# A change to a kernel

A Trainium2 kernel in raw Bass. Each change is traced through the code before it is run; then its result is given, and at the end why.

## The inputs

From the reference program:

~~~python
D_MODEL = 1024
BATCH = 1
SEQ = 256
DEPTH = 2
CHUNK = 64
Q_BLOCK = 128
N_HEADS = 4
HEAD_DIM = 128
BRANCH_W = N_HEADS * HEAD_DIM
RET_DK = HEAD_DIM
RET_DV = HEAD_DIM
GLA_DK = HEAD_DIM // 2
GLA_DV = HEAD_DIM
GLA_LOWRANK = 16
GLA_TAU = 16.0
FOX_D = HEAD_DIM
N_BRANCH = 3
D_FF = 2816
CONV_W = 3
ROPE_BASE = 10000.0
EPS = 1e-6
IN_SPLITS = (
    N_HEADS * RET_DK, N_HEADS * RET_DK, N_HEADS * RET_DV, N_HEADS * RET_DV,
    N_HEADS * GLA_DK, N_HEADS * GLA_DK, N_HEADS * GLA_DV, GLA_LOWRANK, N_HEADS * GLA_DV,
    N_HEADS * FOX_D, N_HEADS * FOX_D, N_HEADS * FOX_D, N_HEADS,
)
IN_W = sum(IN_SPLITS)
F32 = jnp.float32
D_PLE = 256
N_EVEN = (DEPTH + 1) // 2
N_ODD = DEPTH // 2
A_HEADS = 8
A_KV_HEADS = 2
A_GROUP = A_HEADS // A_KV_HEADS
A_HEAD_DIM = 64
A_WIDTH = A_HEADS * A_HEAD_DIM
A_KV_WIDTH = A_KV_HEADS * A_HEAD_DIM
A_WINDOW = 128
A_PREV_CHUNKS = A_WINDOW // CHUNK
B_WIDTH = 512
B_BLOCKS = 8
B_BLOCK = B_WIDTH // B_BLOCKS
B_CONV = 4
RG_C = 8.0
def setup_inputs(seed=0):
    out = dict(first_inputs(seed))
    for name, value in second_inputs(seed + 1).items():
        if name != "x":
            out[name + "_2"] = value
    return out
def setup_inputs(seed=0):
    import zlib
    import numpy as np
    out = dict(_drawn_inputs(seed))
    spreads = {}
    factors = {'norm1_g': 6.695,
     'norm2_g': 7.818,
     'b_gla_a': 8.0,
     'b_fox_f': 8.0,
     'ret_norm_g': 8.0,
     'gla_norm_g': 8.0,
     'q_norm_g': 8.0,
     'k_norm_g': 8.0,
     'b_mg': 8.0,
     'b_conv': 8.0,
     'ple_bg_2': 8.0,
     'a_sinks_2': 8.0,
     'b_conv_b_2': 4.963,
     'b_ba_2': 64.0,
     'b_bx_2': 49.691,
     'c_norm_g_2': 25.766}
    for name, (base, spread) in spreads.items():
        noise = np.random.default_rng([zlib.crc32(name.encode()), seed]).standard_normal(out[name].shape)
        drawn = base * np.exp(spread * noise) if base else spread * noise
        out[name] = jnp.asarray(drawn.astype(out[name].dtype))
    for name, factor in factors.items():
        out[name] = (out[name] * factor).astype(out[name].dtype)
    return out
~~~

## The kernel

This version passes the check below. Parts that the changes do not touch are left out, as marked.

~~~python
import itertools
import math
from contextlib import ExitStack
import numpy as np
import concourse.bass as bass
from concourse import mybir
P = 128
T = 256
D = 1024
KD = D // P
DEPTH = 2
FF = 2816
KF = FF // P
HEADS = 4
CH = 64
# ... lines 16 to 20 left out
A_HEADS = 8
C_HEADS = 8
LEVELS = 7
# ... lines 24 to 99 left out
def vector_columns():
# ... lines 101 to 107 left out
    sizes += [("sinks", A_HEADS), ("b_conv_w", 16), ("b_conv_b", 4), ("b_ba", 4), ("b_bx", 4),
              ("b_lam", 4), ("c_conv_w", 4 * 24), ("c_a_log", 1), ("c_dt", 1), ("c_g", 1)]
# ... lines 110 to 117 left out
TABA = [("bias", A_HEADS * T)]
TABC = [("causal_t", P), ("strict", P), ("level", LEVELS * P), ("sel_c", C_HEADS * P)]
# ... lines 120 to 137 left out
        key = key if isinstance(key, tuple) else (key,)
# ... lines 139 to 144 left out
    def wait_ge(self, *a):
        return self
    def then_inc(self, *a):
        return self
    def matmul(self, *a, **k):
        return self
# ... lines 151 to 197 left out
def weave(main, filler, finished):
    for _ in main:
        finished.add(next(filler, None))
def until(filler, finished, name):
    while name not in finished:
        step = next(filler, "end")
        if step == "end":
            break
        finished.add(step)
def beside(*chains):
    for steps in itertools.zip_longest(*chains):
        yield
def slower(chain, n):
    for i in itertools.count():
        step = next(chain, "end") if i % n == 0 else None
        if step == "end":
# ... lines 214 to 219 stand in the diff
    until(filler, finished, "cv2")
    weave(front(0, "start"), filler, finished)
    weave(front(0, "levels"), slower(filler, 2), finished)
    until(filler, finished, "cv6")
    weave(beside(states(0), front(1, "norm"), ), slower(filler, 4), finished)
# ... lines 225 to 231 stand in the diff
FILL_ONE = [("small", 0, None), ("rk", 0, None), ("rk", 2, "rk"), ("rv", "tokens", "rv"), ("rg", 0, None),
            ("rg", 2, "rg"), ("gq", 0, "gq"), ("gk", 0, "gk"), ("gv", "tokens", "gv"), ("gg", 0, None),
            ("gg", 2, "gg"), ("fq", 0, None), ("fq", 2, "fq"), ("fk", 0, None), ("fk", 2, "fk"),
            ("fv", "tokens", "fv")]
BLOCKS_C = [("cq", 0), ("cq", 2)] + [(name, m0 + m) for name, m0 in (("ck", 0), ("cv", 0), ("cq", 4), ("ck", 4), ("cv", 4),
# ... lines 237 to 244 left out
def build(nc, ins, out_ap, stages):
# ... lines 246 to 298 left out
    with ctx:
# ... lines 300 to 304 left out
        M = Signal(semaphore("products_done"))
        HI = Signal(semaphore("weights_rounded"))
        LO = Signal(semaphore("weights_remaindered"))
        S = Signal(semaphore("scalar_results"))
        V = Signal(semaphore("vector_results"))
# ... lines 310 to 325 left out
        col = sb("col", [P, 64])
# ... lines 327 to 342 left out
        def vcol(name, i=0, n=1, rows=P):
            a, _ = vec_at[name]
            return vec[0:rows, a + i:a + i + n]
        eps_col, ln_eps_col, one_col, ln_eps4_col = (col[:, i:i + 1] for i in range(60, 64))
# ... lines 347 to 356 left out
        norm.y0, norm.rows = ar.get(TT, D), ar.get(2, D)
        norm.diag = norm.rows[:, 1, :].rearrange("p (a b) -> p a b", a=KD)
        norm.grow = norm.rows[:, 0, :]
# ... lines 360 to 384 left out
        one.rows, one.rows2, one.small = ar.get(T), ar.get(T), ar.get(64)
# ... lines 386 to 397 left out
        ab.bias = heads_of(ar.get(widths(TABA)), A_HEADS)
# ... lines 399 to 402 left out
        ab.S, ab.E, ab.small, ab.sc = ar.get(2048), ar.get(2048), ar.get(64), ar.get(8, 384)
        ab.val = heads_of(ab.S[:, 0:1024])
        cc = Views()
        ar = Area(work)
        cc.tab, cc.at = ar.get(widths(TABC)), columns(TABC)
        cc.q, cc.k, cc.v = (ar.get(8, T) for _ in range(3))
        cc.rows, cc.cols = ar.get(4, T), ar.get(TT, 24)
        cc.buf = [ar.get(10 * 512) for _ in range(2)]
        cc.z_part = ar.get(T)
        spare = cc.buf[1]
        cc.pad = [spare[:, i * 518:(i + 1) * 518].rearrange("p (a t) -> p a t", a=2) for i in range(2)]
        cc.con = [spare[:, 1036 + i * 512:1548 + i * 512].rearrange("p (a t) -> p a t", a=2) for i in range(2)]
        cc.ekd, cc.ones = spare[0:8, 2060:2060 + T], spare[0:8, 2060 + T:2060 + T + P]
        cc.beta, cc.gsum, cc.eg, cc.gneg = (cc.rows[0:8, i, :] for i in range(4))
        cc.egc, cc.bec, cc.ekc = ([cc.cols[:, t, 8 * i:8 * i + 8] for t in range(TT)] for i in range(3))
        def CC(name):
            a, w = cc.at[name]
# ... lines 420 to 425 stand in the diff
            v.vt, v.U, v.X, v.Xt, v.T1 = (heads_of(cc.buf[half][:, at + i * 512:at + (i + 1) * 512]) for i in range(5))
            v.kb = v.um0 = v.st = v.X
            v.dec = v.um = v.T1
            v.kt = v.qg = v.U
            v.att = heads_of(cc.v[:, 4 * half + 2 * t:4 * half + 2 * t + 2, :].rearrange("p a t -> p (a t)"))
            v.h0, v.hs, v.tk = 4 * half, slice(4 * half, 4 * half + 4), slice(t * P, (t + 1) * P)
            return v
        chains = {(half, t): chain_views(half, t) for half in range(2) for t in range(TT)}
        cc.sq = [[heads_of(cc.buf[half][:, i * 1024:(i + 1) * 1024]) for i in range(2)] for half in range(2)]
        cc.rs = [cc.buf[half][:, 2048:2048 + T] for half in range(2)]
        HEAD_NORM = {}
# ... lines 437 to 444 left out
        for sec, l, n in (("start", 0, 1), ("wo0", 0, 2), ("down0", 1, 1), ("wo1", 1, 2)):
            gain_of[sec], shift_of[sec] = col[:, 8 * n:8 * n + 8], mods[l][:, 24 * n - 24:24 * n - 16]
# ... lines 447 to 449 left out
        for sec, (l, i) in LN_SITES.items():
            gain_of[sec], shift_of[sec] = vcol(f"ln_g{l}{i}", 0, KD), vcol(f"ln_b{l}{i}", 0, KD)
# ... lines 452 to 458 left out
        def tensor(pe):
            users, seen = [None] * 8, [-1]
            pools, turn = {"all": range(8), "fill": range(3), "chain": range(3, 8), "rows": range(4), "end": range(4, 8)}, {}
            def take(key, signal, *freed, at=None, pool="all"):
                i = pools[pool][turn.get(pool, 0) % len(pools[pool])] if at is None else at
                turn[pool] = turn.get(pool, 0) + (at is None)
                if users[i] is not None:
                    pe.wait_ge(*users[i][0][users[i][1]])
                users[i], bank_of[key] = (signal, freed), i
                return psum[i]
# ... lines 469 to 485 left out
            def project(sec, pair, nk, ms, signal, *freed, operand=None):
                ms = list(ms)
                for i in range(0, len(ms), 2):
                    t = take((sec, ms[i]), signal, *freed, ms[i])
# ... lines 490 to 495 left out
            def project_early(sec, pair, signals, operand):
                ts = [take((sec, 2 * i), *signals[i]) for i in range(2)]
# ... lines 498 to 503 left out
            def project_tokens(sec, pair, n):
                ts = [take((sec, t), S, sec, t) for t in range(TT)]
# ... lines 506 to 527 left out
            def row_steps(sec, pair, nk, operand, pool="all"):
                acc = {(t, n): take(("acc", sec, t, n), V, "x", sec, t, n, pool=pool) for t in range(TT) for n in range(2)}
# ... lines 530 to 560 left out
            def turn_tokens(sec, t, n, banks, src):
                for k in range(4 * n, 4 * n + 4):
                    mm = pe.transpose(halves(banks[k // 2])[:, k % 2, t * P:(t + 1) * P], src[:, t, k * P:(k + 1) * P],
                                      B("ident"))
                    if k % 2:
                        mm.then_inc(*M("turned", sec, t, k // 2))
            def site(sec, between=None):
                plain = sec in ("down1", "pg0")
                banks = [take(("turn", sec, i), V, "h" if plain else "y32", sec, 2 * i + 1) for i in range(4)]
# ... lines 570 to 575 left out
            def gate_rows(sec):
                pe.wait_ge(*V["diag", sec])
                for n in range(2):
                    t = take(("grow", sec, n), S, "grow", sec, n)
                    for j in range(4):
                        mm = pe.matmul(t[:, j * P:(j + 1) * P], B("ones"), norm.diag[:, 4 * n + j, :], start=True,
                                       stop=True)
                    mm.then_inc(*M("grow", sec, n))
            def head_norm(tag, pool="all"):
                x, tmp, rows, sel = HEAD_NORM[tag]
                yield
                t = take(("hn_sum", tag), S, "hn_root", tag, pool=pool)
                pe.wait_ge(*S["hn_sq", tag])
                for h in range(4):
                    mm = pe.matmul(t[0:4, 0:T], B("pick")[:, 8 - h:12 - h], tmp[:, h, :], start=h == 0, stop=h == 3)
                mm.then_inc(*M("hn_sum", tag))
                yield
            def spread(tag, h, pool="all"):
                x, tmp, rows, sel = HEAD_NORM[tag]
                t = take(("hn", tag, h), V, "hn", tag, h, pool=pool)
                pe.wait_ge(*V["hn_rows", tag])
                for j in range(2):
                    mm = pe.matmul(halves(t)[:, j, :], sel[0:4, h + j, :], rows[0:4, 0:T], start=True, stop=True)
                mm.then_inc(*M("hn", tag, h))
            def values(tag, heads, vals, sc, signal, *freed):
                for h in range(heads):
                    if h % 2 == 0:
                        t = take((tag, h), signal, *freed, h)
                    o = halves(t)[:, h % 2, :]
                    pe.matmul(o, vals(h, 0), sc[:, h, 0:T], start=True, stop=False)
                    mm = pe.matmul(o[:, P:T], vals(h, 1), sc[:, h, T:T + P], start=False, stop=True)
                    if h % 2 == 1:
                        mm.then_inc(*M(tag, h - 1))
            def softmax_scores(tag, heads, it, score):
                width, per = P * (it + 1), 4 if it == 0 else 2
                for h0 in range(0, heads, per):
                    t = take((tag, "s", it, h0), V, tag, "s", it, h0)
                    v = t[:, :].rearrange("p (h w) -> p h w", h=per)
                    for h in range(h0, h0 + per):
                        mm = score(h, v[:, h - h0, :], width)
                    mm.then_inc(*M(tag, "s", it, h0))
                    yield
            def softmax_turned(tag, heads, it, E):
# ... lines 619 to 623 left out
                for i in range(0, len(pieces), 4):
                    t = take((tag, "t", it, i), S, tag, "t", it, i)
                    for n, (h, jt) in enumerate(pieces[i:i + 4]):
                        mm = pe.transpose(t[:, n * P:(n + 1) * P], Ev[:, h, jt * P:(jt + 1) * P], B("ident"))
                    mm.then_inc(*M(tag, "t", it, i))
# ... lines 629 to 669 left out
            def gla(l):
                t = take(("gla_z", l), V, "gla_z", l)
                pe.wait_ge(*S[f"small{l}", 0])
                for j in range(2):
                    mm = pe.matmul(halves(t)[:, j, :], one.wa2[32:48, j * P:(j + 1) * P], one.rows[32:48, :],
                                   start=True, stop=True)
                mm.then_inc(*M("gla_z", l))
# ... lines 677 to 679 left out
                for h in range(4):
                    j, lo = h // 2, (h % 2) * 64
                    t = take(("gla_s", l, h), V, "gla_s", l, h)
                    for n in range(4):
                        q = one.gq[lo:lo + 64, j, n * CH:(n + 1) * CH]
                        mm = pe.matmul(t[:, n * CH:(n + 1) * CH], one.kw[n][lo:lo + 64, j, 0:P], q, start=True,
                                       stop=True)
                        if n >= 2:
                            c = T + (n - 2) * CH
                            mm = pe.matmul(t[:, c:c + CH], one.kw[n][lo:lo + 64, j, P:T], q, start=True, stop=True)
                    mm.then_inc(*M("gla_s", l, h))
# ... lines 691 to 700 left out
            def fox(l):
# ... lines 702 to 709 left out
                for it in range(TT):
                    def score(h, o, width, it=it):
                        for c in range(0, width, P):
# ... lines 713 to 716 left out
                            mm = pe.matmul(o[:, w], cum[:, it * P:(it + 1) * P], one.sel[0:4, h, :], start=False,
                                           stop=True)
                        return mm
# ... lines 720 to 729 left out
            def mixer_one(l):
                project_early(f"rq{l}", h_pair, [(S, f"rq{l}", 0), (S, f"rq{l}", 2)], lambda k: V["h", "down0" if l else "start", k])
                finished, filler = set(), filling_one(l)
                until(filler, finished, "rv")
                weave(retention(l), filler, finished)
                until(filler, finished, "gg")
                weave(gla(l), filler, finished)
                until(filler, finished, "all")
                filler = filling_gates(l)
                weave(fox(l), filler, finished)
                until(filler, finished, "all")
# ... lines 741 to 760 left out
            def block(at, freed):
                sec, m = at
                t = take((sec, m), *freed)
# ... lines 764 to 775 left out
            def mixer_ab():
# ... lines 777 to 791 left out
                def recurrence():
# ... lines 793 to 798 left out
                    for w0, name in ((0, "ga"), (4, "gi")):
                        for j in range(0, 4, 2):
                            t = take((name, j), S, name, j)
                            for i in range(2):
                                mm = pe.matmul(halves(t)[:, i, :], ab.wg[:, w0 + j + i, :], ab.cv[:, j + i, :],
                                               start=True, stop=True)
                            mm.then_inc(*M(name, j))
# ... lines 806 to 809 left out
                weave(attention(), filler, finished)
                until(filler, finished, "all")
                rows_product("abo", g_pair, KD, lambda k: V["ya", k // 2 * 2] if k < 4 else V["yb", (k - 4) // 2 * 2])
                site("abo")
            def mixer_c():
                def filling():
                    for i, (name, m) in enumerate(BLOCKS_C):
                        if i < 2:
                            continue
                        t = take((name, m), S, "c_z" if name == "cz" else "c_pad", name, m, pool="fill")
# ... lines 820 to 831 left out
                def decays():
                    yield
                    yield
                    t = take("c_cols", S, "c_cols", pool="chain")
                    pe.wait_ge(*S["c_ekd"])
                    for i in range(TT):
                        for n, src in enumerate((cc.eg, cc.beta, cc.ekd)):
                            c = 24 * i + 8 * n
                            mm = pe.transpose(t[:, c:c + 8], src[:, i * P:(i + 1) * P], B("ident")[0:8, 0:8])
                    mm.then_inc(*M("c_cols"))
                    pe.wait_ge(s_tab, TABLES["c"])
                    yield
                def four(key, fn, *freed, pool="chain"):
                    t = take(key, *freed, pool=pool)
                    for j in range(4):
                        mm = fn(j, t[:, j * P:(j + 1) * P])
                    mm.then_inc(*M(*key))
                def mm_of(lhsT, rhs):
                    return lambda j, o: pe.matmul(o, lhsT(j), rhs(j), start=True, stop=True)
                def turn_of(src):
                    return lambda j, o: pe.transpose(o, src(j), B("ident"))
                def front(half, part_of):
                    h0 = 4 * half
                    if part_of == "norm":
                        yield
                        t = take(("qk_sum", half), S, "qk_root", half, pool="chain")
                        for i, name in enumerate(("cq", "ck")):
                            pe.wait_ge(*S["qk_sq", half, name])
                            for h in range(4):
                                r = 4 * i + h
                                mm = pe.matmul(t[0:8, 0:T], B("pick")[:, 8 - r:16 - r], cc.sq[half][i][:, h, :],
                                               start=r == 0, stop=r == 7)
                        mm.then_inc(*M("qk_sum", half))
                        yield
                        pe.wait_ge(*V["qk_rows", half])
                        for i, name in enumerate(("cq", "ck")):
                            for j in range(0, 4, 2):
                                t = take(("qk", half, name, j), V, "qk", half, name, j, pool="chain")
                                for n in range(2):
                                    mm = pe.matmul(halves(t)[:, n, :], cc.sel[0:8, 4 * i + j + n, :], cc.rs[half][0:8, :],
                                                   start=True, stop=True)
                                mm.then_inc(*M("qk", half, name, j))
                        yield
                    elif part_of == "start":
                        for t in range(TT):
                            c, v = (half, t), chains[half, t]
                            pe.wait_ge(*S["c_conv", "cv", h0 + 2])
                            four(("c_vt", c), turn_of(lambda j: cc.v[:, h0 + j, v.tk]), S, "c_vt", c)
                            four(("c_kb", c), mm_of(lambda j: cc.sel[0:8, h0 + j, :], lambda j: cc.beta[:, v.tk]), V, "c_kb", c)
# ... lines 881 to 884 left out
                            four(("c_diff", c), diff, V, "c_dec", c)
                            yield
                        for t in range(TT):
                            c, v = (half, t), chains[half, t]
                            pe.wait_ge(*V["c_kb", c])
                            four(("c_att", c), mm_of(lambda j: cc.k[:, h0 + j, v.tk], lambda j: cc.q[:, h0 + j, v.tk]),
                                 V, "c_att", c)
                            four(("c_u", c), mm_of(lambda j: cc.k[:, h0 + j, v.tk], lambda j: v.kb[:, j, :]), V, "c_u", c)
                            yield
                    else:
                        for t in range(TT):
                            c, v = (half, t), chains[half, t]
                            pe.wait_ge(*V["c_xt", c, 0])
                            four(("c_X", c), turn_of(lambda j: v.Xt[:, j, :]), S, "c_X", c)
                        yield
                        for n in range(1, LEVELS):
                            for t in range(TT):
                                c, v = (half, t), chains[half, t]
                                pe.wait_ge(*V["c_um", c, n])
                                if n == 1:
                                    pe.wait_ge(*S["c_X", c])
                                four(("c_T", c, n), mm_of(lambda j: v.um[:, j, :], lambda j: v.X[:, j, :]), S, "c_T", c, n)
                            yield
                            for t in range(TT):
# ... lines 909 to 919 stand in the diff
                    c, d = (half, 0), (half, 1)
                    pe.wait_ge(*V["c_xt", c, LEVELS - 1])
                    four(("c_n", c), mm_of(lambda j: v.Xt[:, j, :], lambda j: v.vt[:, j, :]), S, "c_n", c)
                    four(("c_kt", half), turn_of(lambda j: cc.k[:, h0 + j, v.tk]), S, "c_kt", half)
                    four(("c_qg", half), mm_of(lambda j: cc.sel[0:8, h0 + j, :], lambda j: cc.eg[:, w.tk]), V, "c_qg", half)
                    yield
                    pe.wait_ge(*S["c_kt", half])
                    four(("c_st", half), mm_of(lambda j: v.kt[:, j, :], lambda j: v.vt[:, j, :]), S, "c_st", half)
                    pe.wait_ge(*S["c_n", c])
                    four(("c_o", c), mm_of(lambda j: v.T1[:, j, :], lambda j: v.att[:, j, :]), S, "c_o", c)
                    yield
                    pe.wait_ge(*S["c_st", half])
                    four(("c_ks", half), mm_of(lambda j: cc.k[:, h0 + j, w.tk], lambda j: v.st[:, j, :]), V, "c_ks", half)
                    yield
                    pe.wait_ge(*V["c_v", half])
                    four(("c_n", d), mm_of(lambda j: w.Xt[:, j, :], lambda j: w.vt[:, j, :]), S, "c_n", d)
                    yield
                    pe.wait_ge(*S["c_n", d])
                    def both(j, o):
                        pe.matmul(o, v.st[:, j, :], w.qg[:, j, :], start=True, stop=False)
                        return pe.matmul(o, w.T1[:, j, :], w.att[:, j, :], start=False, stop=True)
                    four(("c_o", d), both, S, "c_o", d)
                    yield
                def out(half):
                    pool = "end" if half else "chain"
# ... lines 945 to 951 stand in the diff
                    pass
                site("cwo")
            def p_projection(l):
                g = [group_at(f"pp{l}", k) for k in range(2)]
                pe.wait_ge(*V["h", "p", l])
                pe.wait_ge(*LO[g[1]])
                seen[0] = g[1]
                for t in range(TT):
                    for n in range(2):
                        out = take(("pp", l, t, n), S, "pv", l, t, n, at=bank_of["acc", f"f2d{l}", t, n])
# ... lines 962 to 974 left out
            def per_layer(l):
# ... lines 976 to 978 left out
                for t in range(TT):
                    for n in range(2):
                        acc[t, n] = take(("acc", sec, t, n), S, "sg", sec, t, n)
# ... lines 982 to 1024 left out
        def scalar(act):
            cut, before = [0], []
            def go(out, in_, f, *key, bias=0.0, scale=1.0):
                act.wait_ge(*S.newest())
                act.activation(out, in_, f, bias=bias, scale=scale).then_inc(*S(*key))
# ... lines 1030 to 1039 left out
            def whole(key):
                return psum[bank_of[key]][:, :]
# ... lines 1042 to 1052 left out
            def tokens_out(sec, out, n):
                for t in range(TT):
                    act.wait_ge(*W[sec, t])
                    go(out[:, t, 0:n], whole((sec, t))[:, 0:n], ACT.Copy, sec, t)
            def evacuate(sec, m):
# ... lines 1058 to 1065 left out
                elif name == "small":
                    act.wait_ge(*W[sec, m])
                    go(one.rows[0:48, :], whole((sec, m))[0:48, 0:T], ACT.Copy, sec, m)
                elif name == "mg":
# ... lines 1070 to 1072 left out
                    for j in range(2):
                        go(one.gates[:, m + j, :], halves((sec, m))[:, j, :], ACT.Sigmoid, sec, m,
                           bias=vcol(f"b_mg{l}", m + j))
# ... lines 1076 to 1087 left out
                elif sec == "cab":
                    act.wait_ge(*W[sec, m])
                    go(cc.rows[0:8, 0, :], whole((sec, m))[0:8, 0:T], ACT.Sigmoid)
                    go(cc.rows[0:8, 1, :], whole((sec, m))[32:40, 0:T], ACT.Copy, sec)
                    S.also(sec, m)
            def begin_c(i):
# ... lines 1094 to 1101 left out
                for j in range(2):
                    go(cn[:, j, :], pd[:, j, 3:T + 3], ACT.Identity, "c_con", sec, m,
                       scale=vcol("c_conv_w", 72 + ("cq", "ck", "cv").index(sec) * 8 + m + j))
# ... lines 1105 to 1116 left out
            def site(sec, nk, between=None):
# ... lines 1118 to 1120 left out
                if sec in eps_of:
                    for t in range(TT):
                        act.wait_ge(*V["spread", sec, t])
                        go(norm.std[t], norm.square[t] if sec not in LN_SITES else norm.mean_var[t][:, 1:2], ACT.Sqrt,
                           "std", sec, t, bias=eps_of[sec])
                        act.wait_ge(*V["root", sec, t])
                        for n in range(2):
                            go(norm.y0[:, t, n * 512:(n + 1) * 512], x_tok[:, t, n * 512:(n + 1) * 512], ACT.Identity,
                               "y0", sec, t, n, bias=norm.shift[t] if sec in LN_SITES else 0.0, scale=norm.root[t])
# ... lines 1130 to 1140 left out
            def gate_rows(sec):
                for n in range(2):
                    act.wait_ge(*M["grow", sec, n])
                    go(norm.grow[:, n * 512:(n + 1) * 512], whole(("grow", sec, n)), ACT.Copy, "grow", sec, n)
            def head_norm(tag, eps=EPS, scale=1.0):
                x, tmp, rows, sel = HEAD_NORM[tag]
# ... lines 1147 to 1149 left out
                go(rows[0:4, 0:T], whole(("hn_sum", tag))[0:4, 0:T], ACT.Sqrt, "hn_root", tag,
                   bias=eps_col[0:4, :], scale=scale)
# ... lines 1152 to 1202 left out
            def gla(l):
# ... lines 1204 to 1208 left out
                go(t3, t3, ACT.Ln, "gla_ln", l, bias=one_col)
                for j in range(2):
                    act.wait_ge(*V["gla_d", l, j])
                    c4 = one.t_a[:, 512 + j * T:512 + (j + 1) * T].rearrange("p (n i) -> p n i", n=4)
                    go(ends[:, j, :].unsqueeze(2), c4[:, :, CH - 1:CH], ACT.Exp)
                go(t3, t3, ACT.Exp, "gla_e", l)
# ... lines 1215 to 1225 left out
            def fox(l):
# ... lines 1227 to 1229 left out
                go(t1, t1, ACT.Ln, "fox_ln", l, bias=one_col[0:4, :])
# ... lines 1231 to 1248 left out
            def mixer_one(l):
                come(f"rq{l}", 0, 2)
                finished, filler = set(), filling_one(l)
                until(filler, finished, "rv")
                settle()
                weave(retention(l), filler, finished)
                until(filler, finished, "gg")
                settle()
                weave(gla(l), filler, finished)
                until(filler, finished, "all")
                settle()
                filler = filling_gates(l)
                weave(fox(l), filler, finished)
                until(filler, finished, "all")
# ... lines 1263 to 1271 left out
            def conv_ffn(l):
                for n, (u, g) in enumerate(conv_blocks(l)):
# ... lines 1274 to 1279 left out
                    for j in range(2):
                        f = 2 * n + j
                        go(cv[:, j, :], halves(u)[:, j, :], ACT.Identity, "conv", l, n,
                           bias=vcol(f"b_conv{l}", f), scale=vcol(f"w_conv{l}", 2 * KF + f))
# ... lines 1284 to 1303 left out
            def mixer_ab():
# ... lines 1305 to 1319 left out
                def recurrence():
# ... lines 1321 to 1325 left out
                    for name, dst, bias in (("ga", ab.ga, "b_ba"), ("gi", ab.gi, "b_bx")):
                        for j in range(0, 4, 2):
                            act.wait_ge(*M[name, j])
                            for i in range(2):
                                go(dst[:, j + i, :], halves((name, j))[:, i, :], ACT.Sigmoid, name, j,
                                   bias=vcol(bias, j + i))
                        yield
                    y = col[:, 24:28]
                    go(y, vcol("b_lam", 0, 4), ACT.Abs)
                    go(y, y, ACT.Exp, "ab_lam", scale=-1.0)
# ... lines 1336 to 1338 left out
                    go(ab.ga, ab.ga, ACT.Exp, "ab_a", scale=-1.0)
# ... lines 1340 to 1346 left out
                weave(attention(), filler, finished)
                until(filler, finished, "all")
# ... lines 1349 to 1351 left out
            def mixer_c():
# ... lines 1353 to 1368 left out
                    yield
                round_weights(limit(end_of["cq", 0] - 2))
                round_weights(limit(end_of["cab", 0] - 2))
                begin_c(0)
                evacuate("cab", 0)
                finished, filler = set(), filling()
# ... lines 1375 to 1383 stand in the diff
                    act.wait_ge(*V["c_ekd"])
                    go(cc.ekd, cc.ekd, ACT.Exp, "c_ekd")
                    yield
                    act.wait_ge(*M["c_cols"])
                    go(cc.cols, whole("c_cols")[:, 0:48].rearrange("p (a w) -> p a w", a=TT), ACT.Copy, "c_cols")
                    yield
                def front(half, part_of):
                    h0 = 4 * half
                    if part_of == "norm":
# ... lines 1393 to 1396 left out
                        go(cc.rs[half][0:8, :], whole(("qk_sum", half))[0:8, 0:T], ACT.Sqrt, "qk_root", half,
                           bias=eps_col[0:8, :], scale=float(P))
                        yield
                        yield
                    elif part_of == "start":
                        for t in range(TT):
# ... lines 1403 to 1405 left out
                            for j in range(4):
                                go(v.vt[:, j, :], heads_of(whole(("c_vt", c)))[:, j, :], ACT.Copy, "c_vt", c,
                                   scale=cc.bec[t][:, h0 + j:h0 + j + 1])
                            act.wait_ge(*V["c_dec", c])
                            go(v.dec, v.dec, ACT.Exp, "c_dexp", c)
# ... lines 1411 to 1413 left out
                    else:
                        for t in range(TT):
                            c, v = (half, t), chains[half, t]
                            act.wait_ge(*M["c_X", c])
                            go(v.X, heads_of(whole(("c_X", c))), ACT.Copy, "c_X", c)
                        yield
                        for n in range(1, LEVELS):
                            for t in range(TT):
                                c, v = (half, t), chains[half, t]
                                act.wait_ge(*M["c_T", c, n])
                                go(v.T1, heads_of(whole(("c_T", c, n))), ACT.Copy, "c_T", c, n)
                            yield
                            yield
                def states(half):
                    h0, (v, w) = 4 * half, (chains[half, t] for t in range(TT))
                    c, d = (half, 0), (half, 1)
                    act.wait_ge(*M["c_n", c])
                    for j in range(4):
                        go(v.vt[:, j, :], heads_of(whole(("c_n", c)))[:, j, :], ACT.Copy, scale=cc.ekc[0][:, h0 + j:h0 + j + 1])
                    act.wait_ge(*M["c_kt", half])
                    act.wait_ge(*V["c_xt", c, LEVELS - 1])
                    go(v.kt, heads_of(whole(("c_kt", half))), ACT.Copy, "c_kt", half)
                    go(v.T1, heads_of(whole(("c_n", c))), ACT.Copy, "c_n", c)
                    yield
                    act.wait_ge(*M["c_st", half])
                    go(v.st, heads_of(whole(("c_st", half))), ACT.Copy, "c_st", half)
                    act.wait_ge(*M["c_o", c])
                    go(cc.q[:, v.hs, v.tk], heads_of(whole(("c_o", c))), ACT.Copy, "c_o", c)
                    yield
                    yield
                    act.wait_ge(*M["c_n", d])
                    go(w.T1, heads_of(whole(("c_n", d))), ACT.Copy, "c_n", d)
                    yield
                    act.wait_ge(*V["c_qg", half])
                    act.wait_ge(*M["c_o", d])
                    go(cc.q[:, w.hs, w.tk], heads_of(whole(("c_o", d))), ACT.Copy, "c_o", d)
                    yield
                def out(half):
                    yield from head_norm(("co", half), scale=1.0)
# ... lines 1453 to 1459 stand in the diff
            def p_split(l):
                act.wait_ge(s_p, 32 * l + 16)
                act.wait_ge(*W[ffn_blocks(2, l)[-1][1]])
                go(h_hi[:, 0:2, :], ple.pt, ACT.Copy, "hi", "p", l)
            def p_out(l, i):
                t, n = divmod(i, 2)
                act.wait_ge(*W["pp", l, t, n])
                go(ple.pv[:, t, n * 512:(n + 1) * 512], whole(("pp", l, t, n)), ACT.Copy, "pv", l, t, n)
            def per_layer(l):
                sec = f"pg{l}"
                round_weights(limit(group_at(f"pp{l}", 1)))
                for t in range(TT):
                    for n in range(2):
# ... lines 1473 to 1475 left out
                        go(ple.sg[:, n, :], whole(("acc", sec, t, n)), ACT.Sigmoid, "sg", sec, t, n)
# ... lines 1477 to 1501 left out
        def vector(dve):
            cut, before = [0], []
            def tt(out, a, b, op, *key):
                dve.wait_ge(*V.newest())
                dve.tensor_tensor(out, a, b, op).then_inc(*V(*key))
# ... lines 1507 to 1515 left out
            def reduced(out, a, op, *key):
                dve.wait_ge(*V.newest())
                dve.tensor_reduce(out, a, AX.X, op).then_inc(*V(*key))
# ... lines 1519 to 1528 left out
            def remainder(out, value, hi, *key):
                tt(out, value, hi.bitcast(F32), ALU.subtract, *key)
            def cut_weights(upto):
                while cut[0] < len(loads) and group_of.get(cut[0], -1) <= upto:
# ... lines 1533 to 1535 left out
                    else:
                        n = group_of[s]
                        dve.wait_ge(*HI[n])
                        dve.tensor_tensor(cut_lo[slot_of[n]], raw[s % RAW_SLOTS][:, :, :],
                                          cut_hi[slot_of[n]].bitcast(F32), ALU.subtract).then_inc(*LO(n))
# ... lines 1541 to 1550 left out
            def modulated(l, first, n):
                mod = mods[l]
                dve.wait_ge(*ADA_DONE[l, first + n - 1])
                tt(mod[:, first:first + n], mod[:, first:first + n], vcol(f"b_ada{l}", first, n), ALU.add)
                if first == 0:
                    stt(col[:, 8:16], mod[:, 8:16], 1.0, vcol(f"norm1_g{l}", 0, KD), ALU.add, ALU.mult, "mod", "down0" if l else "start")
                else:
                    stt(col[:, 16:24], mod[:, 32:40], 1.0, vcol(f"norm2_g{l}", 0, KD), ALU.add, ALU.mult, "mod", f"wo{l}")
            def halves(key):
                return psum[bank_of[key]][:, :].rearrange("p (a t) -> p a t", a=2)
            def whole(key):
                return psum[bank_of[key]][:, :]
# ... lines 1563 to 1570 left out
            def evacuate(sec, m):
                name, l = (sec[:-1], int(sec[-1])) if sec[-1] in "01" else (sec, 0)
                if sec == "cab":
                    dve.wait_ge(*S["cab"])
                    ts(cc.gsum, cc.gsum, vcol("c_dt", rows=8), ALU.add, "c_rows")
            def begin_c(i):
# ... lines 1577 to 1583 left out
                for j in range(2):
                    for t in range(2, -1, -1):
                        stt(cn[:, j, :], pd[:, j, t:t + T], vcol("c_conv_w", 24 * t + 8 * part_of + m + j),
# ... lines 1587 to 1605 left out
            def site(sec, nk):
                if nk:
                    cut_weights(limit(group_at(sec, nk - ahead_of[sec] - 1)))
                for t in range(TT):
                    for n in range(2):
                        part_x = x_tok[:, t, n * 512:(n + 1) * 512]
                        if nk:
                            bank = whole(("acc", sec, t, n))
# ... lines 1614 to 1631 left out
                if sec in LN_SITES:
                    dve.wait_ge(s_rows, ROWS[sec])
                    for t in range(TT):
                        tt(x_tok[:, t, :], norm.y0[:, t, :], norm.rows[:, 0, :], ALU.mult)
                        tt(x_tok[:, t, :], x_tok[:, t, :], norm.rows[:, 1, :], ALU.add, "normed", sec)
# ... lines 1637 to 1657 left out
            def head_norm(tag):
                x, tmp, rows, sel = HEAD_NORM[tag]
# ... lines 1660 to 1830 left out
            def conv_ffn(l):
# ... lines 1832 to 1834 left out
                for n, (u, g) in enumerate(blocks):
# ... lines 1836 to 1838 left out
                    for j in range(2):
                        f = 2 * n + j
                        stt(cv[:, j, :], pd[:, j, 1:T + 1], vcol(f"w_conv{l}", KF + f), cv[:, j, :], ALU.mult, ALU.add)
                        stt(cv[:, j, :], pd[:, j, 0:T], vcol(f"w_conv{l}", f), cv[:, j, :], ALU.mult, ALU.add,
# ... lines 1843 to 1866 left out
            def mixer_ab():
# ... lines 1868 to 1873 left out
                def attention():
                    for it in range(TT):
                        yield from softmax("ab", 8, it, lambda h0, per, w: ab.bias[:, h0:h0 + per, T - w:T], 64 ** -0.5,
                                           ab.S, ab.E, ab.small, vcol("sinks", 0, 8))
# ... lines 1878 to 1881 left out
                def recurrence():
# ... lines 1883 to 1889 left out
                    for j in range(4):
                        ts(cv[:, j, :], ab.pad[:, j, 0:T], vcol("b_conv_w", j), ALU.mult, s2=vcol("b_conv_b", j),
                           op1=ALU.add)
                        for t in range(1, 4):
                            stt(cv[:, j, :], ab.pad[:, j, t:t + T], vcol("b_conv_w", 4 * t + j), cv[:, j, :],
# ... lines 1895 to 1897 left out
                    y, s_, s2, acc = (col[:, 24 + 4 * i:28 + 4 * i] for i in range(4))
# ... lines 1899 to 1908 left out
                    ts(y, vcol("b_lam", 0, 4), -1.0, ALU.mult, s2=0.0, op1=ALU.max)
# ... lines 1910 to 1930 left out
                weave(attention(), filler, finished)
                until(filler, finished, "all")
                site("abo", KD)
            def mixer_c():
# ... lines 1935 to 1958 left out
                def decays():
                    g_, t1 = cc.eg, cc.gneg
                    yield
                    ts(t1, cc.gsum, 0.0, ALU.max)
                    dve.wait_ge(*S["c_a"])
                    tt(g_, g_, t1, ALU.add)
                    ts(g_, g_, col[0:8, 40:41], ALU.mult, s2=-1.0, op1=ALU.mult)
# ... lines 1966 to 1970 left out
                    for t in range(TT):
                        tk = slice(t * P, (t + 1) * P)
                        ts(cc.ekd[:, tk], cc.gsum[:, tk], cc.gsum[:, (t + 1) * P - 1:(t + 1) * P], ALU.subtract, "c_ekd",
# ... lines 1974 to 1979 left out
                def front(half, part_of):
                    h0 = 4 * half
                    hs = slice(h0, h0 + 4)
                    def four(*key):
                        dve.wait_ge(*M[key])
                        return heads_of(whole(key))
# ... lines 1986 to 1996 left out
                    elif part_of == "start":
                        for t in range(TT):
                            c, v = (half, t), chains[half, t]
                            tt(v.kb, cc.k[:, hs, v.tk], four("c_kb", c), ALU.mult, "c_kb", c)
                            tt(v.dec, four("c_diff", c), bc(CC("causal_t"), 4), ALU.add, "c_dec", c)
                            yield
                        for t in range(TT):
                            c, v = (half, t), chains[half, t]
                            dve.wait_ge(*S["c_dexp", c])
                            tt(v.att, four("c_att", c), v.dec, ALU.mult, "c_att", c)
                            tt(v.U, four("c_u", c), v.dec, ALU.mult, "c_u", c)
                            tt(v.um0, v.U, bc(cc.levels[:, 0, :], 4), ALU.mult)
                            tt(v.Xt, bc(B("ident"), 4), v.um0, ALU.subtract, "c_xt", c, 0)
                            tt(v.um, v.U, bc(cc.levels[:, 1, :], 4), ALU.mult, "c_um", c, 1)
                            yield
                    else:
                        yield
                        for n in range(1, LEVELS):
# ... lines 2015 to 2025 stand in the diff
                    hs = w.hs
                    def four(*key):
                        dve.wait_ge(*M[key])
                        return heads_of(whole(key))
                    tt(w.qg, cc.q[:, hs, w.tk], four("c_qg", half), ALU.mult, "c_qg", half)
                    yield
                    yield
                    tt(w.T1, four("c_ks", half), bl(cc.egb[:, hs], P), ALU.mult, "c_ks", half)
                    tt(w.vt, w.vt, w.T1, ALU.subtract, "c_v", half)
                    yield
                    yield
                    yield
                def out(half):
                    h0 = 4 * half
                    yield from head_norm(("co", half))
                    for j in range(0, 4, 2):
                        o, z = two_of(cc.q, h0 + j), cc.sq[half][0][:, j:j + 2, :]
                        hi, lo = (g[:, 8 + h0 + j:10 + h0 + j, :].bitcast(F32) for g in (g_hi, g_lo))
                        dve.wait_ge(*M["hn", ("co", half), j])
                        stt(o, o, vcol("c_g"), halves(("hn", ("co", half), j)), ALU.mult, ALU.mult,
                            "hn", ("co", half), j)
                        tt(z, hi, lo, ALU.add)
# ... lines 2048 to 2054 stand in the diff
                dve.wait_ge(*S["hi", "p", l])
                remainder(h_lo[:, 0:2, :], ple.pt, h_hi[:, 0:2, :], "h", "p", l)
            def per_layer(l):
                sec = f"pg{l}"
                cut_weights(limit(group_at(f"pp{l}", 1)))
                for t in range(TT):
# ... lines 2061 to 2068 left out
            for c, value in ((eps_col, EPS), (ln_eps_col, LN_EPS), (one_col, 1.0), (ln_eps4_col, 4 * LN_EPS)):
# ... lines 2070 to 2091 left out
        def gpsimd(pool):
# ... lines 2093 to 2095 left out
            for at in range(n_stages):
# ... lines 2097 to 2101 left out
                elif at in (4, 7):
                    pool.wait_ge(*V["h", "pg0" if at == 7 else "down1", KD - 1])
                    pool.dma_start(norm.rows, ins["ln_rows"][at // 7 * 3]).then_inc(s_rows, 16)
                elif at == 5:
                    pool.wait_ge(*V["h", "f1d0", KD - 1])
                    pool.dma_start(ab.bias, heads_of(ins["taba"], A_HEADS)).then_inc(s_tab, 16)
                    pool.dma_start(ab.wg, ins["rgw"]).then_inc(s_tab, 16)
                    pool.wait_ge(*V["ya", 2])
                    pool.dma_start(norm.rows, ins["ln_rows"][1]).then_inc(s_rows, 16)
                elif at == 8:
# ... lines 2112 to 2114 left out
                    pool.dma_start(norm.rows, ins["ln_rows"][4]).then_inc(s_rows, 16)
                elif at in (6, 9):
# ... lines 2117 to 2119 left out
                    pool.dma_start(norm.rows, ins["ln_rows"][3 * l + 2]).then_inc(s_rows, 16)
# ... lines 2121 to 2153 left out
def pack_vectors(i):
# ... lines 2155 to 2174 left out
    for name, src in (("b_conv_w", "b_conv_w_2"), ("b_conv_b", "b_conv_b_2"), ("b_ba", "b_ba_2"),
                      ("b_bx", "b_bx_2"), ("b_lam", "b_lam_2"), ("c_conv_w", "c_conv_w_2"),
                      ("c_a_log", "c_a_log_2"), ("c_dt", "c_dt_bias_2"), ("c_g", "c_norm_g_2")):
        put(name, i[src][0])
    return out
def matrices(i):
# ... lines 2181 to 2183 left out
    def beside(a, b):
        return np.concatenate([a[:, :2 * P], b[:, :2 * P]], 1)
    for l in range(DEPTH):
# ... lines 2187 to 2199 left out
        out[f"up_first{l}"] = beside(i["w_up"][l], i["w_up"][l][:, FF:])
        for f in (1, 2):
            out[f"f{f}g{l}"], out[f"f{f}u{l}"], out[f"f{f}d{l}"] = (
                i[f"ffn{f}_wg_2"][l], i[f"ffn{f}_wu_2"][l], i[f"ffn{f}_wd_2"][l])
            out[f"f{f}_first{l}"] = beside(i[f"ffn{f}_wg_2"][l], i[f"ffn{f}_wu_2"][l])
# ... lines 2205 to 2233 left out
def tables():
# ... lines 2235 to 2247 left out
        key, qs = jt * P + i[:, None], t[None, jt * P:]
# ... lines 2249 to 2260 left out
    bias = np.zeros((P, A_HEADS, T))
# ... lines 2262 to 2282 left out
    both = np.stack([np.asarray(i["ln_g_2"]), np.asarray(i["ln_b_2"])], 2).astype(np.float32)
# ... lines 2284 to 2313 left out
~~~

## The check

Each version is built for the chip and then run in the instruction-level simulator with its race detector on. The run must end, and the outputs must be finite and agree with the reference within bounds. A version can fail by a data race, a semaphore race, a deadlock, NaN or inf, wrong values, a read of memory that it has not written, or a refusal by the build. The simulator fills memory that was never written with NaN and refuses most reads of bytes that still belong to an earlier tile.

## Change 1, to the kernel above

~~~diff
--- before.py
+++ after.py
@@ -214,6 +214,7 @@
             return
         yield step
 def drive_c(decays, front, states, out, rows, filler, finished):
+    until(filler, finished, "cq0")
     weave(decays, filler, finished)
     until(filler, finished, "ck2")
     weave(front(0, "norm"), filler, finished)
@@ -225,7 +226,7 @@
     weave(front(1, "start"), slower(filler, 4), finished)
     weave(front(1, "levels"), slower(filler, 4), finished)
     until(filler, finished, "cz2")
-    weave(beside(out(0), states(1)), filler, finished)
+    weave(beside(states(1), out(0)), filler, finished)
     until(filler, finished, "all")
     weave(out(1), rows, finished)
     until(rows, finished, "all")
@@ -420,6 +421,8 @@
             return cc.tab[:, a:a + w]
         cc.sel, cc.levels = heads_of(CC("sel_c"), 8), heads_of(CC("level"), LEVELS)
         cc.egb = col[:, 44:52]
+        def halves_of(x, n, second):
+            return x.rearrange("p h (b a s) -> p h b a s", a=2, s=2 ** n)[:, :, :, second, :]
         def chain_views(half, t):
             v = Views()
             at = 2560 * t
@@ -909,11 +912,17 @@
                                 c, v = (half, t), chains[half, t]
                                 pe.wait_ge(*S["c_T", c, n])
                                 pe.wait_ge(*V["c_xt", c, n - 1])
+                                t_ = take(("c_PQ", c, n), V, "c_xt", c, n, pool="chain")
+                                p_, q_ = (t_[:, a * T:(a + 1) * T].rearrange("p (h b s) -> p h b s", h=4, s=2 ** n)
+                                          for a in range(2))
+                                T1, Xt = halves_of(v.T1, n, 0), halves_of(v.Xt, n, 1)
                                 if n < LEVELS - 1:
-                                    four(("c_P", c, n), mm_of(lambda j: v.Xt[:, j, :], lambda j: v.T1[:, j, :]),
-                                         V, "c_Xn", c, n)
-                                four(("c_Q", c, n), mm_of(lambda j: v.T1[:, j, :], lambda j: v.Xt[:, j, :]),
-                                     V, "c_xt", c, n)
+                                    for j in range(4):
+                                        mm = pe.matmul(p_[:, j, :, :], v.Xt[:, j, :], T1[:, j, :, :], start=True, stop=True)
+                                    mm.then_inc(*M("c_P", c, n))
+                                for j in range(4):
+                                    mm = pe.matmul(q_[:, j, :, :], v.T1[:, j, :], Xt[:, j, :, :], start=True, stop=True)
+                                mm.then_inc(*M("c_Q", c, n))
                             yield
                 def states(half):
                     h0, (v, w) = 4 * half, (chains[half, t] for t in range(TT))
@@ -945,7 +954,7 @@
                     yield from head_norm(("co", half), pool)
                     for j in range(0, 4, 2):
                         spread(("co", half), j, pool)
-                    yield
+                        yield
                 rows = row_steps("cwo", g_pair, KD, lambda k: V["c_out", k // 2 * 2], pool="rows")
                 drive_c(decays(), front, states, out, itertools.islice(rows, KD - ahead_of["cwo"]), filler, finished)
                 for _ in rows:
@@ -1375,9 +1384,9 @@
                 def decays():
                     act.wait_ge(*V["c_rows"])
                     go(cc.eg, cc.gsum, ACT.Abs)
+                    go(col[0:8, 40:41], vcol("c_a_log", rows=8), ACT.Exp)
                     go(cc.eg, cc.eg, ACT.Exp, scale=-1.0)
-                    go(cc.eg, cc.eg, ACT.Ln, bias=one_col[0:8, :])
-                    go(col[0:8, 40:41], vcol("c_a_log", rows=8), ACT.Exp, "c_a")
+                    go(cc.eg, cc.eg, ACT.Ln, "c_a", bias=one_col[0:8, :])
                     yield
                     act.wait_ge(*V["c_gc"])
                     go(cc.eg, cc.gsum, ACT.Exp, "c_eg")
@@ -1453,7 +1462,7 @@
                     for j in range(4 * half, 4 * half + 4, 2):
                         act.wait_ge(*V["c_gated", j])
                         go(g_hi[:, j:j + 2, :], cc.q[:, j:j + 2, :], ACT.Copy, "hi", "co", j)
-                    yield
+                        yield
                 drive_c(decays(), front, states, out, iter([None] * 4), filler, finished)
                 act.wait_ge(*V["c_out", 6])
                 site("cwo", KD)
@@ -2015,11 +2024,16 @@
                             yield
                             for t in range(TT):
                                 c, v = (half, t), chains[half, t]
+                                p_, q_ = (whole(("c_PQ", c, n))[:, a * T:(a + 1) * T].rearrange(
+                                    "p (h b s) -> p h b s", h=4, s=2 ** n) for a in range(2))
+                                X, Xt = halves_of(v.X, n, 0), halves_of(v.Xt, n, 1)
                                 if n < LEVELS - 1:
-                                    tt(v.X, v.X, four("c_P", c, n), ALU.subtract, "c_Xn", c, n)
-                                    dve.wait_ge(*M["c_Q", c, n])
+                                    dve.wait_ge(*M["c_P", c, n])
+                                    tt(X, X, p_, ALU.subtract, "c_Xn", c, n)
+                                dve.wait_ge(*M["c_Q", c, n])
+                                if n < LEVELS - 1:
                                     tt(v.um, v.U, bc(cc.levels[:, n + 1, :], 4), ALU.mult, "c_um", c, n + 1)
-                                tt(v.Xt, v.Xt, four("c_Q", c, n), ALU.subtract, "c_xt", c, n)
+                                tt(Xt, Xt, q_, ALU.subtract, "c_xt", c, n)
                             yield
                 def states(half):
                     h0, w = 4 * half, chains[half, 1]
@@ -2048,7 +2062,7 @@
                         tt(o, o, z, ALU.mult, "c_gated", h0 + j)
                         dve.wait_ge(*S["hi", "co", h0 + j])
                         remainder(g_lo[:, h0 + j:h0 + j + 2, :], o, g_hi[:, h0 + j:h0 + j + 2, :], "c_out", h0 + j)
-                    yield
+                        yield
                 drive_c(decays(), front, states, out, iter([None] * 4), filler, finished)
                 site("cwo", KD)
             def p_split(l):
~~~

### Trace

1. The hunks, in order.
   - a) `drive_c` gains `until(filler, finished, "cq0")` ahead of `weave(decays, ...)`.
   - b) `beside(out(0), states(1))` becomes `beside(states(1), out(0))` for every engine.
   - c) A new helper `halves_of(x, n, second)` gives a view of `v.X`, `v.Xt` or `v.T1`.
   - d) In the PE `front` levels, products P and Q were two `four(...)` banks. They are now one bank `("c_PQ", c, n)`, P in columns 0:256 and Q in 256:512, freed by `V["c_xt", c, n]`.
   - e) The `yield` in PE `out` moves into the `j` loop. ACT and DVE `out` change the same way.
   - f) ACT `decays` moves the `c_a_log` Exp earlier and puts the key `"c_a"` on the Ln.
   - g) The DVE levels read P and Q from the shared bank and update only half the columns of X and Xt.

2. Hunk a. Does the filler ever yield `"cq0"`? The PE filler begins with `if i < 2: continue`, and the names it yields for ("cq", 0) lie in omitted lines. `until` breaks on `"end"`, so a missing name would drain the filler early and would not loop for ever. The deciding lines are left out, so no finding rests on this.

3. Hunk f. The old order was Abs, Exp, Ln, then Exp into `col[0:8, 40:41]` with `"c_a"`. The new order is Abs, Exp into col, Exp, then Ln with `"c_a"`. DVE does `dve.wait_ge(*S["c_a"])` before `tt(g_, g_, t1, ...)` and before the read of `col[0:8, 40:41]`. Each `go` begins with `act.wait_ge(*S.newest())`, so completion of the last implies the earlier three have completed. The write to col and the write to `cc.eg` both precede the signal. Closed.

4. Hunk c, shapes and algebra. `x.rearrange("p h (b a s) -> p h b a s", a=2, s=2**n)` on [128, 4, 128] gives b = 64 / 2^n.
   - n=1: s=2, b=32. n=3: s=8, b=8. n=6: s=64, b=1. In each case h·b·s = 256 columns, so the P half plus the Q half is 512 fp32, or 2048 bytes, exactly one bank.
   - Are the dropped columns always zero in P? `v.Xt = ident - um0` is the transpose of X. Suppose the level mask couples a pair of 2^n blocks in one direction, as the recursion needs. Then P = X·T1 has nonzero columns only in the first block of each pair, which is `second=0` on T1 and X.
   - Q = T1ᵀ·Xt is the transpose of P, with columns in the second block, which is `second=1` on Xt. The mask table is in omitted lines, but both selections agree with each other under it.
   - Operand legality: each DVE subtract has one PSUM input and an fp32 SBUF destination. The h and b steps (128 and 2s) collapse, since b·2s = 128. The matmul outputs 64 contiguous columns per head, within one bank. No refusal appears.

5. Hunk d, accumulation bits. Each of the eight matmuls has `start=True, stop=True` in one bank. The Trainium skill page on PSUM says `first_mm` clears bits and leaves data, so the P columns survive the Q matmuls, and nothing accumulates. Closed for values.

6. Hunk d, SBUF hazards.
   - `v.um` and `v.T1` are the same bytes. `um` for level n+1 is written after `dve.wait_ge(*M["c_Q", c, n])`. P was issued before Q, and matmuls finish in program order, so both readers of T1 are done.
   - `v.X` is rewritten after `M["c_P", c, n]`. Its reader, the `c_T` product, was issued earlier still.
   - `v.Xt` is rewritten after `M["c_Q", c, n]`, which covers P's stationary read too.
   - The next `c_T` waits `V["c_um", c, n+1]`, later than the X subtract on DVE. The SBUF side closes.

7. Hunk d, reuse of the bank. `users` holds (V, ("c_xt", c, n)), and the next `take` of that bank waits for the Xt subtract. This is the last reader, and the X subtract precedes it on DVE, whose `tt` waits `V.newest()`. Reuse closes.

8. Hunks d and g together: can DVE read the bank while PE still writes it? For c = (0, 0), n=1:
   - PE issues four P matmuls into columns 0:256, the fourth with `then_inc(*M("c_P", c, n))`. It then issues four Q matmuls into columns 256:512 of the same `t_`, the last with `then_inc(*M("c_Q", c, n))`. No PE wait stands between the two groups.
   - DVE does `dve.wait_ge(*M["c_P", c, n])`, then `tt(X, X, p_, ALU.subtract, "c_Xn", c, n)`, and only afterwards `dve.wait_ge(*M["c_Q", c, n])`.
   - If the M value at P is m, then Q completes at m+1. DVE is released at m, while the four Q matmuls write.

9. Does any other wait hold the subtract back? The only other wait in `tt` is `V.newest()`, DVE's own previous result. For t=0 that result precedes this pair, and for t=1 it is t=0's `c_xt`, which says nothing of t=1's Q. `bank_of` names one physical bank for both views, and the matmuls and the subtract cover partitions 0 to 127. So PE write and DVE read of one bank in all four quadrants are unordered. In the earlier code `("c_P", c, n)` and `("c_Q", c, n)` were separate `take`s in the five-bank `chain` pool, so reading P while Q was produced touched different banks. The Trainium skill page on PSUM states that a TensorE write against a VectorE read in one bank and quadrant collides even at disjoint columns.

10. How often is it met? For n = 1 to 5, both t and both halves: 20 pairs. At n=6 no P exists and only `M["c_Q"]` is waited on, so that trip is clean. At n=3 the eight matmuls have the same order as at n=1. The missing edge is the same on each of the 20.

11. Hunks b and e. All engines take the new `beside` order through the common `drive_c`. PE, ACT and DVE `out` each gain one yield per `j`. DVE at j waits `S["hi", "co", h0 + j]`, and ACT at j waits `V["c_gated", j]`, signalled earlier in the same DVE step. PE `states(1)` waits `V["c_v", half]`, which comes from DVE's second `states` segment of work and needs `c_ks`. The printed part shows no cycle. The yields inside the ACT and DVE `head_norm` are omitted.

12. Weighing. Decay reordering, the half-column algebra, the T1/um alias and bank reuse all close. The filler name and hidden yields cannot be settled and show no fault. The unordered DVE read of P against PE's Q writes in one bank follows from printed lines on every schedule, because no wait orders them. The values would probably agree if the accesses happened to miss each other, so the race detector should be what reports it. The forecast is a PSUM bank conflict in the first level of `front(0, "levels")`.

Verdict before the run: it fails with a data race (chance of passing: 10 in 100).

### Result

The version failed with a data race.

~~~text
PsumBankConflict: PSUM bank conflict (core 0): DVE READ(psum3) and the earlier PE WRITE(psum3) both use PSUM bank 3, partitions 0-31, and nothing orders them: the earlier instruction is PE instruction #11922 and engine DVE is only synchronized with PE instructions through #11918.
Prior Instruction I-13308 :  PE Matmult out=[dt.float32@psum3_set+448:[[512, 128], [1, 64]]] in=[dt.float32@work_set+11314:[[19900, 128], [4, 32], [1, 2]], dt.float32@work_set+11824:[[19900, 128], [1, 128]]] start_tensor_calc=True stop_tensor_calc=True tile_size=(128, 128) tile_position=(0, 0)  update:S[products_done]++1
Current Instruction I-24066 : DVE TensorTensor wait:S[vector_results]>=929 out=[dt.float32@work_set+10416:[[19900, 128], [4, 128], [1, 2]]] in=[dt.float32@work_set+10416:[[19900, 128], [4, 128], [1, 2]], dt.float32@psum3_set:[[512, 128], [1, 256]]] op=AluOpType.subtract  update:S[vector_results]++1
~~~

## Trying a fix

Step 8 found this fault. DVE, synchronized through PE #11918, has only `M["c_P", c, n]`, while #11922, writing psum3+448, ends Q in bank 3. The read of `p_` needs `M["c_Q", c, n]` first; moving that wait keeps the shared bank.

~~~diff
--- before.py
+++ after.py
@@ -2028,9 +2028,7 @@
                                     "p (h b s) -> p h b s", h=4, s=2 ** n) for a in range(2))
                                 X, Xt = halves_of(v.X, n, 0), halves_of(v.Xt, n, 1)
-                                if n < LEVELS - 1:
-                                    dve.wait_ge(*M["c_P", c, n])
-                                    tt(X, X, p_, ALU.subtract, "c_Xn", c, n)
                                 dve.wait_ge(*M["c_Q", c, n])
                                 if n < LEVELS - 1:
+                                    tt(X, X, p_, ALU.subtract, "c_Xn", c, n)
                                     tt(v.um, v.U, bc(cc.levels[:, n + 1, :], 4), ALU.mult, "c_um", c, n + 1)
                                 tt(Xt, Xt, q_, ALU.subtract, "c_xt", c, n)
~~~

Q is issued after P on PE and both count on `products_done`, so the earlier wait covers both products before any DVE read of the bank, at every level. PE needs no DVE result between P and Q, so the move adds no cycle. What remains is a fault that the first one hid: the new `beside` order or the extra yields in `out`, whose `head_norm` partners are partly left out. Chance of passing: 85 in 100.

The patched version passed the check.

The run confirms that the wait on `M["c_Q", c, n]`, placed ahead of the read of `p_`, clears the conflict in the simulator; the patched version was not run on a chip. The patch cures the fault and keeps the shared bank. It gives up the overlap of the X subtract with the Q matmuls, and leaves `M("c_P", c, n)` without a printed waiter. No run tested hunks a, b, e and f alone.

## Why change 1 failed

The rule is the Trainium skill's page on PSUM: TensorE and VectorE may not use one bank and quadrant at the same time, even at disjoint columns. Before the change, separate `four(...)` banks for P and Q protected these lines.

A chip would be harmed if the accesses overlap (not run): the skill measured PSUM_COLLISION and mostly wrong reads for this pairing.

The trace in hindsight. Steps 8 and 9 decided it, and both hold. Step 10's count stands: five levels, two t, two halves give 20 pairs, and n = 6 has no P.

Step 2 left `"cq0"` open, step 4 took the mask's direction on supposition, and step 11 left `head_norm`'s yields unseen; all three rested on left-out lines. Step 11 also miscounts: each `out` had one yield after its loop of two `j` and now has two inside it, so it gains one yield in all, not one per `j`. The verdict does not rest on that count. The patched version keeps those hunks and the half-column algebra, so its pass shows no deadlock and no values out of bounds from them together in the simulator. The unordered use of the shared bank was the one fault shown.

To carry over. When two products are packed into one PSUM bank to be read separately, check that each read is ordered against every matmul that writes the same bank and quadrant: the reader waits for that matmul, or the matmul waits for the read. Disjoint columns do not separate TensorE writes from VectorE reads.
